# NSA value projection: last chunk, PSUM evacuation and first V staging moved behind head 0's scores

A Trainium2 kernel in raw Bass, reviewed for correctness before it was run.

## The reference

~~~python
import jax, jax.numpy as jnp
from jax import lax
import numpy as np
D_MODEL = 1024
BATCH = 1
SEQ = 512
DEPTH = 2
N_MIXERS = 2
N_RET_LAYERS = (DEPTH + 1) // 2
N_NSA_LAYERS = DEPTH // 2
D_FF = 2816
RMS_EPS = 1e-6
RET_HEADS = 4
RET_DK = D_MODEL // RET_HEADS
RET_DV = 2 * RET_DK
RET_CHUNK = 128
RET_ROPE_BASE = 10000.0
RET_IN = RET_HEADS * (2 * RET_DK + 2 * RET_DV)
NSA_HEADS = 16
NSA_GROUPS = 4
NSA_HPG = NSA_HEADS // NSA_GROUPS
NSA_DH = 64
NSA_KV = NSA_GROUPS * NSA_DH
CMP_LEN = 32
CMP_STRIDE = 16
CMP_HID = 256
SLC_LEN = 64
N_SEL = 8
WINDOW = 512
NSA_QBLOCK = 32
NSA_IN = NSA_HEADS * NSA_DH + 6 * NSA_KV + 3 * NSA_HEADS
NUM_BUCKETS = 32
MAX_DISTANCE = 128
NEG_INF = -1e30
SEL_BIG = 1e9
kernel_name = "hybrid_retention_nsa_macaron"
def rmsnorm(x, g):
    xf = x.astype(jnp.float32)
    y = xf * lax.rsqrt(jnp.mean(xf * xf, axis=-1, keepdims=True) + RMS_EPS)
    return (y * g.astype(jnp.float32)).astype(x.dtype)
def headnorm(a, g):
    af = a.astype(jnp.float32)
    return af * lax.rsqrt(jnp.mean(af * af, axis=-1, keepdims=True) + RMS_EPS) * g.astype(jnp.float32)
def swiglu_ffn(x, norm_g, w_gu, w_down):
    h = rmsnorm(x, norm_g) @ w_gu
    a, b = jnp.split(h, 2, axis=-1)
    return (jax.nn.silu(a) * b) @ w_down
def t5_bucket(dist):
    n = jnp.maximum(dist, 0)
    max_exact = NUM_BUCKETS // 2
    nf = jnp.maximum(n, max_exact).astype(jnp.float32)
    large = max_exact + (jnp.log(nf / max_exact) / np.float32(np.log(MAX_DISTANCE / max_exact))
                         * (NUM_BUCKETS - max_exact)).astype(jnp.int32)
    large = jnp.minimum(large, NUM_BUCKETS - 1)
    return jnp.where(n < max_exact, n, large)
def rotary(x, pos):
    half = x.shape[-1] // 2
    inv_freq = RET_ROPE_BASE ** (-jnp.arange(half, dtype=jnp.float32) / half)
    ang = pos[:, None] * inv_freq[None, :]
    cos, sin = jnp.cos(ang), jnp.sin(ang)
    x1, x2 = x[..., :half], x[..., half:]
    return jnp.concatenate([x1 * cos - x2 * sin, x1 * sin + x2 * cos], axis=-1)
def retention(xn, w_in, w_out):
    B, T, _ = xn.shape
    H, dk, dv, C = RET_HEADS, RET_DK, RET_DV, RET_CHUNK
    N = T // C
    h = xn @ w_in
    q, k, v, g = jnp.split(h, [H * dk, 2 * H * dk, 2 * H * dk + H * dv], axis=-1)
    q = q.reshape(B, T, H, dk).transpose(0, 2, 1, 3).astype(jnp.float32)
    k = k.reshape(B, T, H, dk).transpose(0, 2, 1, 3).astype(jnp.float32)
    v = v.reshape(B, T, H, dv).transpose(0, 2, 1, 3).astype(jnp.float32)
    pos = jnp.arange(T, dtype=jnp.float32)
    q = rotary(q, pos)
    k = rotary(k, pos) * (dk ** -0.5)
    log_gamma = jnp.log(1.0 - 2.0 ** (-5.0 - jnp.arange(H, dtype=jnp.float32)))
    i = jnp.arange(C)
    diff = i[:, None] - i[None, :]
    intra = jnp.where(diff >= 0, jnp.exp(log_gamma[:, None, None] * jnp.maximum(diff, 0)), 0.0)
    q_dec = jnp.exp(log_gamma[:, None] * (i + 1))[:, :, None]
    k_dec = jnp.exp(log_gamma[:, None] * (C - 1 - i))[:, :, None]
    chunk_dec = jnp.exp(log_gamma * C)[:, None, None]
    def to_chunks(a):
        return a.reshape(B, H, N, C, a.shape[-1]).transpose(2, 0, 1, 3, 4)
    def step(S, qkv):
        qc, kc, vc = qkv
        s = jnp.einsum('bhid,bhjd->bhij', qc, kc) * intra
        o = (jnp.einsum('bhij,bhjv->bhiv', s, vc)
             + jnp.einsum('bhid,bhdv->bhiv', qc * q_dec, S))
        S = chunk_dec * S + jnp.einsum('bhjd,bhjv->bhdv', kc * k_dec, vc)
        return S, o
    S0 = jnp.zeros((B, H, dk, dv), jnp.float32)
    _, o = lax.scan(step, S0, (to_chunks(q), to_chunks(k), to_chunks(v)))
    o = o.transpose(1, 2, 0, 3, 4).reshape(B, H, T, dv)
    o = o * lax.rsqrt(jnp.mean(o * o, axis=-1, keepdims=True) + RMS_EPS)
    o = o.transpose(0, 2, 1, 3).reshape(B, T, H * dv)
    o = jax.nn.silu(g.astype(jnp.float32)) * o
    return o.astype(xn.dtype) @ w_out
def masked_softmax(s, valid):
    p = jax.nn.softmax(jnp.where(valid, s, NEG_INF), axis=-1)
    return jnp.where(valid, p, 0.0)
def nsa(xn, w_in, w_out, q_gain, k_gain, cmp_pos, cmp_w1, cmp_w2, rel_bias):
    B, T, _ = xn.shape
    H, G, P, dh, QB = NSA_HEADS, NSA_GROUPS, NSA_HPG, NSA_DH, NSA_QBLOCK
    n_cmp = (T - CMP_LEN) // CMP_STRIDE + 1
    n_slc = T // SLC_LEN
    n_sel = min(N_SEL, n_slc)
    sizes = [H * dh] + [NSA_KV] * 6 + [3 * H]
    parts = jnp.split(xn @ w_in, list(np.cumsum(sizes)[:-1]), axis=-1)
    q_, kc_, vc_, ks_, vs_, kw_, vw_, gate_ = parts
    def heads(a, n):
        return a.reshape(B, T, n, dh).transpose(0, 2, 1, 3)
    q = headnorm(heads(q_, H), q_gain).reshape(B, G, P, T, dh)
    cidx = np.arange(n_cmp)[:, None] * CMP_STRIDE + np.arange(CMP_LEN)[None, :]
    def compress(a, j):
        blocks = a[:, :, cidx] + cmp_pos[j]
        flat = blocks.reshape(B, G, n_cmp, CMP_LEN * dh)
        return jax.nn.gelu(flat @ cmp_w1[j]) @ cmp_w2[j]
    k_cmp = headnorm(compress(heads(kc_, G), 0), k_gain[0])
    v_cmp = compress(heads(vc_, G), 1)
    k_slc = headnorm(heads(ks_, G), k_gain[1]).reshape(B, G, n_slc, SLC_LEN, dh)
    v_slc = heads(vs_, G).reshape(B, G, n_slc, SLC_LEN, dh)
    pad = ((0, 0), (0, 0), (WINDOW, 0), (0, 0))
    k_win = jnp.pad(headnorm(heads(kw_, G), k_gain[2]), pad)
    v_win = jnp.pad(heads(vw_, G), pad)
    gates = jax.nn.sigmoid(gate_.astype(jnp.float32)).reshape(B, T, 3, G, P).transpose(0, 2, 3, 4, 1)
    ci = np.arange(n_cmp) * CMP_STRIDE
    sj = np.arange(n_slc) * SLC_LEN
    overlap = jnp.asarray(((ci[:, None] < sj[None, :] + SLC_LEN) &
                           (ci[:, None] + CMP_LEN > sj[None, :])).astype(np.float32))
    cmp_end = jnp.arange(n_cmp) * CMP_STRIDE + CMP_LEN - 1
    tbl = rel_bias.astype(jnp.float32)
    tbl_hp = tbl.reshape(NUM_BUCKETS, G, P)
    tbl_g = tbl_hp.transpose(1, 0, 2)
    bi = jnp.arange(B)[:, None, None, None]
    gi = jnp.arange(G)[None, :, None, None]
    scale = dh ** -0.5
    blk_ids = jnp.arange(n_slc)
    def dense_bias(dist):
        return tbl_hp[t5_bucket(dist)].transpose(2, 3, 0, 1)
    def block(qb):
        t0 = qb * QB
        qpos = t0 + jnp.arange(QB)
        qblk = lax.dynamic_slice_in_dim(q, t0, QB, axis=3)
        gblk = lax.dynamic_slice_in_dim(gates, t0, QB, axis=4)
        s = (jnp.einsum('bgpqd,bgnd->bgpqn', qblk, k_cmp) * scale
             + dense_bias(qpos[:, None] - cmp_end[None, :]))
        p_c = masked_softmax(s, cmp_end[None, :] <= qpos[:, None])
        o_c = jnp.einsum('bgpqn,bgnd->bgpqd', p_c, v_cmp)
        imp = jnp.einsum('bgpqn,nj->bgqj', p_c, overlap)
        cur = qpos // SLC_LEN
        forced = ((blk_ids[None, :] == 0) | (blk_ids[None, :] == cur[:, None])
                  | (blk_ids[None, :] == cur[:, None] - 1))
        imp = jnp.where(forced, SEL_BIG, jnp.where(blk_ids[None, :] <= cur[:, None], imp, -SEL_BIG))
        _, sel = lax.top_k(imp, n_sel)
        ks = k_slc[bi, gi, sel].reshape(B, G, QB, n_sel * SLC_LEN, dh)
        vs = v_slc[bi, gi, sel].reshape(B, G, QB, n_sel * SLC_LEN, dh)
        kpos = (sel[..., None] * SLC_LEN + jnp.arange(SLC_LEN)).reshape(B, G, QB, n_sel * SLC_LEN)
        dist = qpos[None, None, :, None] - kpos
        bias_s = jnp.moveaxis(tbl_g[gi, t5_bucket(dist)], -1, 2)
        s = jnp.einsum('bgpqd,bgqkd->bgpqk', qblk, ks) * scale + bias_s
        p_s = masked_softmax(s, (dist >= 0)[:, :, None])
        o_s = jnp.einsum('bgpqk,bgqkd->bgpqd', p_s, vs)
        kw = lax.dynamic_slice_in_dim(k_win, t0, QB + WINDOW, axis=2)
        vw = lax.dynamic_slice_in_dim(v_win, t0, QB + WINDOW, axis=2)
        wpos = t0 - WINDOW + jnp.arange(QB + WINDOW)
        dist_w = qpos[:, None] - wpos[None, :]
        valid_w = (dist_w >= 0) & (dist_w < WINDOW) & (wpos[None, :] >= 0)
        s = jnp.einsum('bgpqd,bgkd->bgpqk', qblk, kw) * scale + dense_bias(dist_w)
        p_w = masked_softmax(s, valid_w)
        o_w = jnp.einsum('bgpqk,bgkd->bgpqd', p_w, vw)
        return (gblk[:, 0, ..., None] * o_c + gblk[:, 1, ..., None] * o_s
                + gblk[:, 2, ..., None] * o_w)
    o = lax.map(block, jnp.arange(T // QB))
    o = o.transpose(1, 0, 4, 2, 3, 5).reshape(B, T, H * dh)
    return o.astype(xn.dtype) @ w_out
def setup_inputs(seed: int = 0) -> dict:
    key = jax.random.key(seed)
    ks = jax.random.split(key, 20)
    f32 = jnp.float32
    def w(k, shape, fan_in):
        return jax.random.normal(k, shape, f32) * (fan_in ** -0.5)
    def gain(k, shape):
        return 1.0 + 0.02 * jax.random.normal(k, shape, f32)
    return {
        "x": jax.random.normal(ks[0], (BATCH, SEQ, D_MODEL), f32),
        "ffn1_norm": gain(ks[1], (DEPTH, D_MODEL)),
        "ffn1_w_gu": w(ks[2], (DEPTH, D_MODEL, 2 * D_FF), D_MODEL),
        "ffn1_w_down": w(ks[3], (DEPTH, D_FF, D_MODEL), D_FF),
        "mix_norm": gain(ks[4], (DEPTH, D_MODEL)),
        "ffn2_norm": gain(ks[5], (DEPTH, D_MODEL)),
        "ffn2_w_gu": w(ks[6], (DEPTH, D_MODEL, 2 * D_FF), D_MODEL),
        "ffn2_w_down": w(ks[7], (DEPTH, D_FF, D_MODEL), D_FF),
        "ret_w_in": w(ks[8], (N_RET_LAYERS, D_MODEL, RET_IN), D_MODEL),
        "ret_w_out": w(ks[9], (N_RET_LAYERS, RET_HEADS * RET_DV, D_MODEL), RET_HEADS * RET_DV),
        "nsa_w_in": w(ks[10], (N_NSA_LAYERS, D_MODEL, NSA_IN), D_MODEL),
        "nsa_w_out": w(ks[11], (N_NSA_LAYERS, NSA_HEADS * NSA_DH, D_MODEL), NSA_HEADS * NSA_DH),
        "nsa_q_gain": gain(ks[12], (N_NSA_LAYERS, NSA_DH)),
        "nsa_k_gain": gain(ks[13], (N_NSA_LAYERS, 3, NSA_DH)),
        "nsa_cmp_pos": 0.1 * jax.random.normal(ks[14], (N_NSA_LAYERS, 2, CMP_LEN, NSA_DH), f32),
        "nsa_cmp_w1": w(ks[15], (N_NSA_LAYERS, 2, CMP_LEN * NSA_DH, CMP_HID), CMP_LEN * NSA_DH),
        "nsa_cmp_w2": w(ks[16], (N_NSA_LAYERS, 2, CMP_HID, NSA_DH), CMP_HID),
        "rel_bias": 0.5 * jax.random.normal(ks[17], (NUM_BUCKETS, NSA_HEADS), f32),
    }
def reference(x, ffn1_norm, ffn1_w_gu, ffn1_w_down, mix_norm, ffn2_norm, ffn2_w_gu, ffn2_w_down,
              ret_w_in, ret_w_out, nsa_w_in, nsa_w_out, nsa_q_gain, nsa_k_gain,
              nsa_cmp_pos, nsa_cmp_w1, nsa_cmp_w2, rel_bias):
    for layer in range(DEPTH):
        x = x + 0.5 * swiglu_ffn(x, ffn1_norm[layer], ffn1_w_gu[layer], ffn1_w_down[layer])
        xn = rmsnorm(x, mix_norm[layer])
        j = layer // N_MIXERS
        if layer % N_MIXERS == 0:
            m = retention(xn, ret_w_in[j], ret_w_out[j])
        else:
            m = nsa(xn, nsa_w_in[j], nsa_w_out[j], nsa_q_gain[j], nsa_k_gain[j],
                    nsa_cmp_pos[j], nsa_cmp_w1[j], nsa_cmp_w2[j], rel_bias)
        x = x + m
        x = x + 0.5 * swiglu_ffn(x, ffn2_norm[layer], ffn2_w_gu[layer], ffn2_w_down[layer])
    return x
_drawn_inputs = setup_inputs
def setup_inputs(seed=0):
    import zlib
    import numpy as np
    out = dict(_drawn_inputs(seed))
    spreads = {}
    factors = {'ffn1_norm': 3.98,
     'ffn2_norm': 5.564,
     'nsa_q_gain': 53.716,
     'nsa_k_gain': 47.978,
     'mix_norm': 3.762,
     'nsa_cmp_pos': 6.994,
     'rel_bias': 38.681}
    for name, (base, spread) in spreads.items():
        noise = np.random.default_rng([zlib.crc32(name.encode()), seed]).standard_normal(out[name].shape)
        drawn = base * np.exp(spread * noise) if base else spread * noise
        out[name] = __import__('jax').numpy.asarray(drawn.astype(out[name].dtype))
    for name, factor in factors.items():
        out[name] = (out[name] * factor).astype(out[name].dtype)
    return out
~~~

## The kernel before

This version passed the check below.

Parts that the change does not touch are left out, as marked.

~~~python
from contextlib import ExitStack
import numpy as np
import concourse.bass as bass
from concourse import mybir
F32 = mybir.dt.float32
F32R = mybir.dt.float32r
ALU = mybir.AluOpType
ACT = mybir.ActivationFunctionType
P = 128
D = 1024
T = 512
KT = D // P
TT = T // P
F = 2816
FT = F // P
EPS = 1e-6
RH, DK, DV = 4, 256, 512
NH, NG, HPG, DH = 16, 4, 4, 64
CMP_LEN, CMP_STRIDE = 32, 16
NC = (T - CMP_LEN) // CMP_STRIDE + 1
NCP = NC + 1
GN = NG * NC
LP = CMP_LEN // 2
BUCKETS = 32
REL = 640
BIG = 1e30
SLOTS = 4
CW = 1024
UP, DOWN = 2 * FT, FT
C_FFN = [0, 0, 0, 0]
C_FFN[0] = 0
C_RET = C_FFN[0] + UP + DOWN
C_FFN[1] = C_RET + RH * 16
C_FFN[2] = C_FFN[1] + UP + DOWN
C_NSA = C_FFN[2] + UP + DOWN
C_NOUT = C_NSA + 28
C_FFN[3] = C_NOUT + 8
NCHUNK = C_FFN[3] + UP + DOWN
G_FFN = [2, 0, 0, 0]
G_RET = G_FFN[0] + FT
G_FFN[1] = G_RET + RH * 8
G_FFN[2] = G_FFN[1] + FT
G_NSA = G_FFN[2] + FT
G_FFN[3] = G_NSA + 10
NS, NTT = 12, 9
SLC, WIN, CMPB = 0, 1, 2
LAG = 1
V_LAG = 3
V_LEFT = NS - LAG - V_LAG
O_AT = 3
P_OFF = [0, 128, 384, 768]
PB = 1280
PW = 2 * PB + TT * NCP
# ... lines 54 to 57 left out
def trunk(nc, x_in, stream, norm_g, gate_w, cmp_w2, cmp_pos, qk_gain, rel, c_sq, c_rot, c_dec, c_rel, rel_rows, out):
    ctx = ExitStack()
    with ctx:
        def sem(name):
            return ctx.enter_context(nc.semaphore(name))
        def sb(name, shape, dt=F32, scope=ctx):
            return scope.enter_context(nc.sbuf_tensor(name, shape, dt))
# ... lines 65 to 142 left out
        HN_FREE = (3, 5, 7, 8, 9, 10)
# ... lines 144 to 149 left out
        ps = ctx.enter_context(nc.psum_tensor("ps", [P, 8, T], F32))
# ... lines 151 to 236 left out
        y_stored = sem("y_stored")
        def chunk(c0, i=None, step=0):
            if i is None:
                return c0, c0 % SLOTS, c0 // SLOTS
# ... lines 241 to 243 left out
        def _(sp):
            def load(ch):
                c, slot, turn = ch
                sp.dma_start(raw[:, slot, :], stream[c]).then_inc(raw_landed[slot], 16)
            sp.dma_start(relw[0:BUCKETS, :], rel).then_inc(rel_in, 16)
            sp.dma_start(onehot[:, :], c_rel).then_inc(rel_in, 16)
# ... lines 250 to 267 left out
            loads(SLOTS, C_RET)
            sp.wait_ge(chunk_mm, C_RET)
            sp.dma_start(rotq[:, :, :], c_rot).then_inc(ret_in, 16)
            sp.dma_start(dec[:, :, :], c_dec).then_inc(ret_in, 16)
            loads(C_RET + SLOTS, C_NSA - C_RET)
            sp.wait_ge(chunk_mm, C_NSA)
            sp.dma_start(gwf[:, :, :], gate_w).then_inc(ret_in, 16)
            sp.dma_start(pos[:, :, :], cmp_pos).then_inc(ret_in, 16)
            sp.dma_start(w2[:, :, :, :], cmp_w2).then_inc(ret_in, 16)
            loads(C_NSA + SLOTS, C_NOUT - C_NSA - SLOTS)
            sp.wait_ge(rel_stored, 16)
            sp.wait_ge(cmp_ready, 2)
            sp.wait_ge(gates_set, 1)
            def bias(h, b):
# ... lines 282 to 301 left out
        def _(pool):
            def low(ch):
                c, slot, turn = ch
                pool.wait_ge(chunk_hi, c + 1)
                nc.gpsimd.tensor_tensor(wl[:, slot, :], raw[:, slot, :], wh[:, slot, :].bitcast(F32),
                                        ALU.subtract).then_inc(chunk_lo, 1)
            def lows(c0, c1):
                n = c1 - c0
                if n >= SLOTS:
                    with pool.Fori(0, n // SLOTS) as i:
                        for k in range(SLOTS):
                            low(chunk(c0 + k, i, SLOTS))
# ... lines 314 to 316 left out
            def sum_squares(m):
                add = nc.gpsimd.tensor_tensor
                pool.wait_ge(sq_ready, m * KT + 2)
                add(acc, sq[:, 0, :], sq[:, 1, :], ALU.add).then_inc(sq_sum, 1)
                for d in range(2, KT):
                    pool.wait_ge(sq_ready, m * KT + d + 1)
                    pool.wait_ge(sq_sum, m * (KT - 1) + d - 1)
                    add(acc, acc, sq[:, d % 2, :], ALU.add).then_inc(sq_sum, 1)
            nc.gpsimd.memset(pmark[:, :], 0.0).then_inc(pool_set, 1)
            pool.wait_ge(pool_set, 1)
            ahead = SLOTS - 1
            lows(0, ahead)
# ... lines 329 to 333 left out
            def sum_outputs(h):
                pool.wait_ge(osq_ready, h * 4 + 4)
                for v in range(1, 4):
                    if v > 1:
                        pool.wait_ge(osq_sum, h * 3 + (v - 1))
                    nc.gpsimd.tensor_tensor(osq[0], osq[0], osq[v], ALU.add).then_inc(osq_sum, 1)
            with pool.Fori(0, RH - 1) as h:
                sum_outputs(h)
                for k in range(16):
                    low(chunk(C_RET + 16 + k, h, 16))
            sum_outputs(RH - 1)
            at = C_RET + 64
            for m, c0 in ((2, C_FFN[1]), (3, C_FFN[2]), (4, C_NSA)):
                lows(at, c0 + ahead)
                sum_squares(m)
                at = c0 + ahead
            lows(at, C_NOUT)
            def stage_v(g):
                src = vf[:, :, :, g, :].rearrange("p t b d -> p (t b) d")
                vv = vst[:, :, :, :].rearrange("p t b d -> p (t b) d")
                if not (isinstance(g, int) and g == 0):
                    pool.wait_ge(apv_mm, g * HPG * NTT)
                nc.gpsimd.tensor_copy(vv[:, :, 0:DH], src).then_inc(vst_half, 1)
                nc.gpsimd.tensor_copy(vcst[:, 0:DH], vcf[:, g, :]).then_inc(vst_half, 1)
                pool.wait_ge(vst_half, g * 3 + 2)
                nc.gpsimd.tensor_tensor(pmark[:, 1:2], pmark[:, 1:2], pmark[:, 1:2], ALU.mult).then_inc(vst_half, 1)
                nc.gpsimd.tensor_tensor(vv[:, :, DH:2 * DH], src, vv[:, :, 0:DH].bitcast(F32),
                                        ALU.subtract).then_inc(vst_ready, 1)
                nc.gpsimd.tensor_tensor(vcst[:, DH:2 * DH], vcf[:, g, :], vcst[:, 0:DH].bitcast(F32),
                                        ALU.subtract).then_inc(vst_ready, 1)
            pool.wait_ge(cmp_ready, 1)
            pool.wait_ge(vf_ready, TT)
            stage_v(0)
            def scale(h, hh, br):
                b = hh % 2
                pool.wait_ge(pool_set, h * 3 + (br + 1))
                pool.wait_ge(coef_ready, h * 3 + (br + 1))
                nc.gpsimd.tensor_tensor(pmark[:, 0:1], pmark[:, 0:1], pmark[:, 0:1], ALU.mult).then_inc(pool_set, 1)
                for ti in range(TT):
                    o, n = p_slice(br, ti)
                    k = br * TT + ti
                    nc.gpsimd.tensor_scalar(pr[:, b, o:o + n], pr[:, b, o:o + n], coef[:, b, k:k + 1],
                                            1.0, ALU.mult, ALU.mult).then_inc(p_scaled, 1)
            for hh in range(HPG):
                for br in range(3):
                    scale(hh, hh, br)
            with pool.Fori(1, NG) as g:
                for hh in range(HPG):
                    for br in range(3):
                        scale(g * HPG + hh, hh, br)
                        if (hh, br) == (0, WIN):
                            stage_v(g)
            lows(C_NOUT, C_FFN[3] + ahead)
            sum_squares(5)
            lows(C_FFN[3] + ahead, NCHUNK)
        @block.scalar
        def _(act):
            def high(ch, first=False):
                c, slot, turn = ch
                act.wait_ge(raw_landed[slot], turn * 16 + 16)
                if not first:
                    act.wait_ge(chunk_mm, c - (SLOTS - 1))
                nc.scalar.activation(wh[:, slot, :], raw[:, slot, :], ACT.Copy).then_inc(chunk_hi, 1)
            def after(c0, n=1, i=None, step=0):
                for c in range(c0, c0 + n):
                    if c + SLOTS < NCHUNK:
                        high(chunk(c + SLOTS, i, step))
            def square(m, d):
                if d >= 2:
                    act.wait_ge(sq_sum, m * (KT - 1) + max(1, d - 2))
                nc.scalar.activation(sq[:, d % 2, :], x[:, d, :], ACT.Square).then_inc(sq_ready, 1)
            def root(m):
                act.wait_ge(ss_mm, m + 1)
                nc.scalar.activation(std[:, 0, :], ps[:, 6, :], ACT.Sqrt, bias=eps[:, 0:1],
                                     scale=1.0 / D).then_inc(std_ready, 1)
            def norm_later(m, tiles=range(KT)):
                for d in tiles:
                    act.wait_ge(x_ready, m * KT + d + 1)
                    nc.scalar.activation(xh[:, d, :], x[:, d, :], ACT.Copy, scale=gain[:, m, d:d + 1]).then_inc(xh_ready, 1)
                    square(m, d)
            def ffn(m, following=None):
                c0, u0 = C_FFN[m], m * FT
                root((0, 2, 3, 5)[m])
                with act.Fori(0, FT // 2) as i:
                    for k in range(2):
                        after(c0 + 2 * k, 2, i, 4)
                        act.wait_ge(a_scaled, i * 2 + (u0 + k + 1))
                        nc.scalar.activation(uf[:, k, :], uf[:, k, :], ACT.Silu).then_inc(silu_ready, 1)
                if following is None:
                    wide_last(c0 + UP, FT)
                else:
# ... lines 425 to 440 left out
            act.wait_ge(consts_set, 3)
            nc.scalar.activation(amark[:, :], eps[:, :], ACT.Copy).then_inc(act_step, 1)
            act.wait_ge(act_step, 1)
            act.wait_ge(consts_in, 16 * 2)
# ... lines 445 to 448 left out
            root(1)
            def ret_qk(c0, i=None, step=0):
                after(c0, 4, i, step)
            def ret_main(h, c0, i=None, step=0):
                after(c0, 4, i, step)
                after(c0 + 4, 4, i, step)
# ... lines 455 to 463 left out
            def ret_std(h):
                act.wait_ge(oss_mm, h + 1)
                nc.scalar.activation(std[:, 0, :], ps[:, 4, :], ACT.Sqrt, bias=eps[:, 0:1],
                                     scale=1.0 / DV).then_inc(ostd_ready, 1)
            ret_qk(C_RET)
            with act.Fori(0, RH - 1) as h:
# ... lines 470 to 490 left out
            def head_std(n):
# ... lines 492 to 495 left out
                nc.scalar.activation(std[:, :, :], ps[:, b:b + 2, :], ACT.Sqrt, bias=eps[:, 0:1],
                                     scale=1.0 / DH).then_inc(hstd_ready, 1)
            def gelu(j, c):
                after(c, 4)
                act.wait_ge(chunk_mm, c + 4)
                nc.scalar.activation(gl[:, j, :, :], ps[:, 2:4, 0:GN], ACT.Gelu_apprx_tanh).then_inc(gelu_ready, 1)
            c0 = C_NSA
            after(c0, 4)
            head_sq(0, c0 + 4)
            gelu(0, c0 + 6)
            head_std(0)
            head_sq(1, c0 + 10)
            gelu(1, c0 + 12)
            head_std(1)
            head_sq(2, c0 + 16)
            head_sq(3, c0 + 18)
            head_std(2)
            head_sq(4, c0 + 20)
            head_std(3)
            head_sq(5, c0 + 22)
            head_std(4)
            act.wait_ge(gate_mm, 1)
            act.wait_ge(rcol_ready, 1)
            for i in range(TT):
                g = ps[:, 0, i * 48:(i + 1) * 48].rearrange("p (b h) -> p b h", b=3)
                nc.scalar.activation(gates[:, :, :, i].rearrange("p h b -> p b h"), g, ACT.Sigmoid,
                                     scale=rcol[:, i:i + 1]).then_inc(sig_ready, 1)
            head_std(5)
            act.wait_ge(w2_mm, 1)
            nc.scalar.activation(kct[:, 0, :], ps[0:DH, 1, 0:GN], ACT.Square).then_inc(kcsq_ready, 1)
            act.wait_ge(kcss_mm, 1)
            nc.scalar.activation(kct[:, 1, :], ps[0:DH, 3, 0:GN], ACT.Sqrt, bias=eps[0:DH, 0:1],
                                 scale=1.0 / DH).then_inc(kcstd_ready, 1)
            nc.scalar.activation(amark[:, :], eps[:, :], ACT.Exp).then_inc(act_step, 1)
            act.wait_ge(chunk_mm, C_NOUT)
            for t in range(TT):
                nc.scalar.activation(vf[:, t, :, :, :].rearrange("p b g d -> p (b g d)"), ps[:, 4 + t, :], ACT.Copy,
                                     scale=rcol[:, t:t + 1]).then_inc(vf_ready, 1)
            def exp(h, b, k):
                o, n = p_slice(k // TT, k % TT)
                act.wait_ge(sc_read, h * NS + k + 1)
                nc.scalar.activation(pr[:, b, o:o + n], pr[:, b, o:o + n], ACT.Exp, bias=mn[:, b, k:k + 1],
                                     scale=-1.0, accum_out=rsum[:, b, k:k + 1]).then_inc(exp_done, 1)
            def pt_high(h, hh, k):
                act.wait_ge(pt_mm, h * NTT + k + 1)
                if not (isinstance(h, int) and h == 0 and k < 3):
                    act.wait_ge(apv_mm, h * NTT + k - 2)
                np_, n = (NCP, T) if k == 8 else (P, T - P * (k % 4))
                nc.scalar.activation(pth[k % 3][0:np_, 0:n], ps[0:np_, 3 + k % 3, 0:n], ACT.Copy).then_inc(pt_hi, 1)
            def o_high(h, tile, hh):
                s = DH * (hh % 2)
                act.wait_ge(apv_mm, (h + 1) * NTT)
                nc.scalar.activation(xh[s:s + DH, tile, :], ps[0:DH, 6 + hh % 2, :], ACT.Copy).then_inc(o_half, 1)
            def step_of(h, hh, g, more=True):
                for k in range(NS):
                    if LAG <= k < LAG + NTT:
                        pt_high(h, hh, k - LAG)
                    if k == O_AT and not (isinstance(h, int) and h == 0):
                        o_high(h - 1, g * 2 + (hh - 1) // 2, (hh + 1) % 2)
                    if more:
                        exp(h + 1, (hh + 1) % 2, k)
                    elif k in (2, 4, 6, 8):
                        high(chunk(C_NOUT + k // 2 - 1))
            for k in range(NS):
                exp(0, 0, k)
            for hh in range(HPG):
                step_of(hh, hh, 0)
            with act.Fori(1, NG - 1) as g4:
                for hh in range(HPG):
                    step_of(g4 * HPG + hh, hh, g4)
            for hh in range(HPG):
                step_of(NH - HPG + hh, hh, NG - 1, more=hh < HPG - 1)
            o_high(NH - 1, NH // 2 - 1, HPG - 1)
            after(C_NOUT, 7)
            norm_later(5)
            after(C_NOUT + 7)
            ffn(3)
            for n in (0, 1, 2, 3, 5, 7):
                act.wait_ge(y_mm, n + 1)
                q, t = n // 4, n % 4
                nc.scalar.activation(xin[:, t, q * T:(q + 1) * T], ps[:, n, :], ACT.Copy).then_inc(y_rest, 1)
        @block.tensor
        def _(pe):
            mm = nc.tensor.matmul
            def tall(g, parity, chunks, moving, n=T, kpc=4, ready=None):
                last_k = kpc * len(chunks) - 1
                pe.wait_ge(pair_free, g - 1)
                for ci, (c, slot, turn) in enumerate(chunks):
                    pe.wait_ge(chunk_lo, c + 1)
                    for r in range(kpc):
                        k = ci * kpc + r
                        if ready is not None:
                            ready(k)
                        hi, lo = moving(k)
                        for ab in range(2):
                            col = r * 2 * P + ab * P
                            o = ps[:, 2 * parity + ab, 0:n]
                            w_h, w_l = wh[:, slot, col:col + P], wl[:, slot, col:col + P]
                            mm(o, w_h, hi, start=k == 0, stop=False)
                            mm(o, w_h, lo, start=False, stop=False)
                            last = mm(o, w_l, hi, start=False, stop=k == last_k)
                    last.then_inc(chunk_mm, 1)
            def from_x(k):
                return xh[:, k, :], xl[:, k, :]
            def natural(chunks, ready=None):
                for ci, (c, slot, turn) in enumerate(chunks):
                    pe.wait_ge(chunk_lo, c + 1)
                    for r in range(2):
                        k = 2 * ci + r
                        w_h, w_l = wh[:, slot, r * T:(r + 1) * T], wl[:, slot, r * T:(r + 1) * T]
                        for t in range(TT):
                            o = ps[:, 4 + t, :]
                            x_h, x_l = xh[:, k, t * P:(t + 1) * P], xl[:, k, t * P:(t + 1) * P]
                            mm(o, x_h, w_h, start=k == 0, stop=False)
                            mm(o, x_h, w_l, start=False, stop=False)
                            last = mm(o, x_l, w_h, start=False, stop=k == KT - 1)
                    last.then_inc(chunk_mm, 1)
            def wide_chunk(ch, f_h, f_l, order, start, stop):
                c, slot, turn = ch
                pe.wait_ge(chunk_lo, c + 1)
                for d in order:
                    w_h, w_l = wh[:, slot, d * P:(d + 1) * P], wl[:, slot, d * P:(d + 1) * P]
                    mm(ps[:, d, :], w_h, f_h, start=start, stop=False)
                    mm(ps[:, d, :], w_h, f_l, start=False, stop=False)
                    last = mm(ps[:, d, :], w_l, f_h, start=False, stop=stop)
                    if stop and d < KT - 1:
                        last.then_inc(down_mm, 1)
                last.then_inc(chunk_mm, 1)
            def norm(m):
                pe.wait_ge(sq_sum, (m + 1) * (KT - 1))
                mm(ps[:, 6, :], ones[:, :], std[:, 1, :], start=True, stop=True).then_inc(ss_mm, 1)
            def ffn(m):
                c0, g0, u0 = C_FFN[m], G_FFN[m], m * FT
                nm = (0, 2, 3, 5)[m]
                tall(g0, 0, [chunk(c0), chunk(c0 + 1)], from_x, ready=lambda kt: pe.wait_ge(xn_ready, nm * KT + kt + 1))
                norm(nm)
                tall(g0 + 1, 1, [chunk(c0 + 2), chunk(c0 + 3)], from_x)
# ... lines 633 to 636 left out
                pe.wait_ge(u_ready, u0 + 1)
                first = list(range(4, 8)) + list(range(4))
                c, slot, turn = chunk(cd)
                pe.wait_ge(chunk_lo, c + 1)
                for d in first:
                    if d == 0:
                        pe.wait_ge(pair_free, g0 + FT)
                    w_h, w_l = wh[:, slot, d * P:(d + 1) * P], wl[:, slot, d * P:(d + 1) * P]
                    mm(ps[:, d, :], w_h, uh[:, 0, :], start=True, stop=False)
                    mm(ps[:, d, :], w_h, ul[:, 0, :], start=False, stop=False)
                    last = mm(ps[:, d, :], w_l, uh[:, 0, :], start=False, stop=False)
                last.then_inc(chunk_mm, 1)
                n = (FT - 2) // 4
                with pe.Fori(0, n) as i:
# ... lines 651 to 672 left out
            ffn(0)
            def ret_qk_q(g, c0, i=None, step=0, ready=None):
                tall(g, 0, [chunk(c0, i, step), chunk(c0 + 1, i, step)], from_x, ready=ready)
            def ret_qk_k(g, c0, i=None, step=0):
                tall(g, 1, [chunk(c0, i, step), chunk(c0 + 1, i, step)], from_x)
            def ret_main(h, g0, c0, i=None, step=0):
                natural([chunk(c0 + k, i, step) for k in range(4)])
                pe.wait_ge(qk_ready, h * 2 + 2)
# ... lines 681 to 705 left out
            def ret_ss(h):
                pe.wait_ge(on_ready, h * 4 + 4)
                pe.wait_ge(osq_sum, h * 3 + 3)
                mm(ps[:, 4, :], ones[:, :], osq[0], start=True, stop=True).then_inc(oss_mm, 1)
            def ret_out(h, g0, c0, i=None, step=0, ks=range(4), ready=None):
                for k in ks:
                    tall(g0 + k, k % 2, [chunk(c0 + k, i, step)], lambda v: (onh[:, v, :], onl[:, v, :]), ready=ready)
            ret_qk_q(G_RET, C_RET, ready=lambda kt: pe.wait_ge(xn_ready, KT + kt + 1))
            norm(1)
            ret_qk_k(G_RET + 1, C_RET + 2)
# ... lines 716 to 725 left out
            ret_main(RH - 1, g, C_RET + 52)
            ret_out(RH - 1, g + 2, C_RET + 60, ks=[0], ready=lambda v: pe.wait_ge(on_ready, (RH - 1) * 4 + v + 1))
            ret_ss(RH - 1)
            ret_out(RH - 1, g + 2, C_RET + 60, ks=[1, 2, 3])
            ffn(1)
            ffn(2)
            def pair(n, c, ready=None):
                tall(G_NSA + n, n % 2, [chunk(C_NSA + c), chunk(C_NSA + c + 1)], from_x, ready=ready)
            def head_ss(n):
# ... lines 735 to 741 left out
            def compress(j, n, c):
                pe.wait_ge(uc_ready, j + 1)
                tall(G_NSA + n, n % 2, [chunk(C_NSA + c + k) for k in range(4)],
                     lambda l2: (uch[:, l2 * GN:(l2 + 1) * GN], ucl[:, l2 * GN:(l2 + 1) * GN]), n=GN)
            pair(0, 0, ready=lambda kt: pe.wait_ge(xn_ready, 4 * KT + kt + 1))
            norm(4)
            pair(1, 2)
# ... lines 749 to 765 left out
            head_ss(4)
            pe.wait_ge(gw_ready, 1)
            pe.wait_ge(pair_free, G_NSA + 9)
            for t in range(TT):
                for k in range(KT):
                    o = ps[:, 0, t * 48:(t + 1) * 48]
                    x_h, x_l = xh[:, k, t * P:(t + 1) * P], xl[:, k, t * P:(t + 1) * P]
                    mm(o, x_h, gwh[:, k, :], start=k == 0, stop=False)
                    mm(o, x_h, gwl[:, k, :], start=False, stop=False)
                    last = mm(o, x_l, gwh[:, k, :], start=False, stop=k == KT - 1)
            last.then_inc(gate_mm, 1)
            pe.wait_ge(gelu_ready, 2)
            for g in range(NG):
                for t in range(2):
                    mm(ps[0:NC, 1, P + g * DH:P + (g + 1) * DH], gl[:, 1, t, g * NC:(g + 1) * NC], w2[:, 1, t, :],
                       start=t == 0, stop=t == 1)
            for t in range(2):
                last = mm(ps[0:DH, 1, 0:GN], w2[:, 0, t, :], gl[:, 0, t, :], start=t == 0, stop=t == 1)
            last.then_inc(w2_mm, 1)
            head_ss(5)
            pe.wait_ge(hstd_ready, 6)
            pe.wait_ge(kcsq_ready, 1)
            pe.wait_ge(pair_free, G_NSA + 10)
            mm(ps[0:DH, 3, 0:GN], ones[0:DH, 0:DH], kct[:, 0, :], start=True, stop=True).then_inc(kcss_mm, 1)
            natural([chunk(C_NSA + 24 + k) for k in range(4)])
            def score(h, g, b, k):
                br, ti = k // TT, k % TT
                if not (isinstance(h, int) and h == 0 and k < 3):
                    pe.wait_ge(sc_read, h * NS + (k - 2))
                q = qs[:, b, ti * P:(ti + 1) * P]
                n = p_slice(br, ti)[1]
                if br == CMPB:
                    n += 1
                    m_h, m_l = kch[:, g, 0:n], kcl[:, g, 0:n]
                else:
                    m_h, m_l = kh[:, br, g, 0:n], kl[:, br, g, 0:n]
                o = ps[:, k % 3, 0:n]
                mm(o, q, m_h, start=True, stop=False)
                mm(o, q, m_l, start=False, stop=True).then_inc(sc_mm, 1)
            def turn(h, hh, k):
                b = hh % 2
                if not (isinstance(h, int) and h == 0 and k < 3):
                    pe.wait_ge(pt_ready, h * NTT + (k - 2))
                for ti in range(0 if k == 8 else k % 4, TT):
                    po = p_slice(CMPB if k == 8 else k // 4, ti)[0]
                    if k == 8:
                        last = nc.tensor.transpose(ps[0:NCP, 3 + k % 3, ti * P:(ti + 1) * P],
                                                   pr[:, b, po:po + NCP], ident)
                    else:
# ... lines 815 to 830 left out
            def step_of(h, hh, g, more=True):
                if more:
                    pe.wait_ge(qs_ready, h + 2)
                for k in range(NS):
                    if more:
                        score(h + 1, g + (hh + 1) // HPG, (hh + 1) % 2, k)
                    t = k - LAG
                    if 0 <= t < NTT:
                        if t % 4 == 0:
                            pe.wait_ge(p_scaled, h * NS + (t + 4))
                        turn(h, hh, t)
                    if t == 0 and not (isinstance(h, int) and h == 0):
                        for v in range(V_LEFT, NTT):
                            values(h - 1, (hh + 3) % HPG, v)
                    if t == V_LAG:
                        if hh == 0:
                            pe.wait_ge(vst_ready, g * 2 + 2)
                        if not (isinstance(h, int) and h < 2):
                            pe.wait_ge(o_ready, h - 1)
                    if 0 <= t - V_LAG < NTT:
                        values(h, hh, t - V_LAG)
            pe.wait_ge(cmp_ready, 3)
            pe.wait_ge(qs_ready, 1)
            for k in range(NS):
                score(0, 0, 0, k)
            for hh in range(HPG):
                step_of(hh, hh, 0)
            with pe.Fori(1, NG - 1) as g4:
                for hh in range(HPG):
                    step_of(g4 * HPG + hh, hh, g4)
            for hh in range(HPG):
                step_of(NH - HPG + hh, hh, NG - 1, more=hh < HPG - 1)
            for v in range(V_LEFT, NTT):
                values(NH - 1, HPG - 1, v)
            pe.wait_ge(sc_read, NH * NS)
            for f in range(8):
                pe.wait_ge(o_ready, NH if f == 0 else 2 * f + 2)
                wide_chunk(chunk(C_NOUT + f), xh[:, f, :], xl[:, f, :], range(KT), f == 0, f == 7)
            ffn(3)
            def turn_back(t, ds):
                for d in ds:
                    last = nc.tensor.transpose(ps[:, 4 * (d // 4) + t, d % 4 * P:(d % 4 + 1) * P],
                                               x[:, d, t * P:(t + 1) * P], ident)
                return last
            pe.wait_ge(x_ready, 7 * KT - 4)
            for t in range(TT):
                turn_back(t, range(4)).then_inc(y_mm, 1)
            pe.wait_ge(x_ready, 7 * KT - 1)
            for t in range(3):
                turn_back(t, range(4, 7))
# ... lines 881 to 885 left out
        def _(dve):
            V = nc.vector
            class Steps:
                n, i, per, start = 0, None, 0, 0
                def __call__(self, ins):
                    self.add(ins)
# ... lines 892 to 895 left out
                def wait(self, but=0):
                    n = self.n - but
                    dve.wait_ge(dve_step, n if self.i is None else self.i * self.per + n)
                def loop(self, i, per, first=0):
                    self.i, self.per, self.start = i, per, self.n
                    self.n -= first * per
                def end(self, count, first=0):
                    assert self.n + first * self.per - self.start == self.per, (self.n + first * self.per - self.start, self.per)
                    self.i, self.n = None, self.start + self.per * count
            step = Steps()
            def split(hi, lo, src):
# ... lines 907 to 911 left out
            def gained_low(m, d):
                dve.wait_ge(xh_ready, m * KT + d + 1)
                V.scalar_tensor_tensor(xl[:, d, :], x[:, d, :], gain[:, m, d:d + 1], xh[:, d, :].bitcast(F32),
                                       ALU.mult, ALU.subtract).then_inc(xn_ready, 1)
            def residual(n, c_last, scale, m=None):
                for d in range(KT):
                    if d < KT - 1:
                        dve.wait_ge(down_mm, n * (KT - 1) + d + 1)
                    else:
                        dve.wait_ge(chunk_mm, c_last + 1)
                    V.scalar_tensor_tensor(x[:, d, :], ps[:, d, :], scale, x[:, d, :], ALU.mult,
                                           ALU.add).then_inc(x_ready, 1)
                    if m is not None and d:
                        gained_low(m, d - 1)
                if m is not None:
                    gained_low(m, KT - 1)
            def ffn(m, after=None):
                c0, u0 = C_FFN[m], m * FT
                invert((0, 2, 3, 5)[m])
                with dve.Fori(0, FT // 2) as i:
                    step.loop(i, 4)
                    for k in range(2):
                        f = i * 2 + k
                        dve.wait_ge(chunk_mm, i * 4 + (c0 + 2 * k + 2))
                        V.tensor_tensor(uf[:, k, :], ps[:, 2 * k, :], std[:, 0, :], ALU.mult).then_inc(a_scaled, 1)
                        V.tensor_tensor(bf[:, k, :], ps[:, 2 * k + 1, :], std[:, 0, :], ALU.mult).then_inc(pair_free, 1)
# ... lines 938 to 966 left out
            def rotate(h, c_end, which):
                b = 2 * which
                rot = (rotq, rotk)[which]
                dve.wait_ge(chunk_mm, c_end)
                V.tensor_tensor(rt[:, 0, :], ps[:, b, :], rot[:, 0, :], ALU.mult)
                V.tensor_tensor(rt[:, 1, :], ps[:, b + 1, :], rot[:, 1, :], ALU.mult)
# ... lines 973 to 977 left out
            def ret_values(t):
                step(V.tensor_copy(vh[:, t, :], ps[:, 4 + t, :]))
                return V.tensor_tensor(vl[:, t, :], ps[:, 4 + t, :], vh[:, t, :].bitcast(F32), ALU.subtract)
            def ret_main(h, c0, g0, i=None, n=0):
                dve.wait_ge(chunk_mm, chunk(c0, i, 16)[0] + 4)
                ret_values(0)
                for j in range(TT):
# ... lines 985 to 994 left out
                for k in range(2):
                    b = 2 * k
                    dve.wait_ge(chunk_mm, chunk(c0, i, 16)[0] + (6 + b))
                    V.tensor_tensor(sx[:, b:b + 2, :], ps[:, b:b + 2, :], twice(rn), ALU.mult).then_inc(pair_free, 1)
                    dve.wait_ge(pair_free, g0 + (k + 1))
# ... lines 1000 to 1016 left out
            def ret_invert(h):
                dve.wait_ge(ostd_ready, h + 1)
                step(V.reciprocal(std[:, 0, :], std[:, 0, :]))
            def ret_residual(c0, i=None, last=False):
                for k in range(4):
                    b = 2 * (k % 2)
                    dve.wait_ge(chunk_mm, chunk(c0 + k, i, 16)[0] + 1)
                    step(V.tensor_tensor(rt[:, b:b + 2, :], ps[:, b:b + 2, :], twice(std[:, 0, :]), ALU.mult))
                    ins = V.tensor_tensor(x[:, 2 * k:2 * k + 2, :], x[:, 2 * k:2 * k + 2, :], rt[:, b:b + 2, :], ALU.add)
# ... lines 1026 to 1060 left out
            def inputs(j):
                dve.wait_ge(chunk_mm, C_NSA + 2 * j + 2)
                for g in range(NG):
                    for par in range(2):
# ... lines 1065 to 1085 left out
            def head_copy(n):
                b = (0, 0, 0, 2, 0, 2)[n]
                dve.wait_ge(chunk_mm, C_NSA + (6, 12, 18, 20, 22, 24)[n])
                V.tensor_tensor(hpair[n], ps[:, b:b + 2, :], twice(nrn), ALU.mult).then_inc(pair_free, 1)
            def head_norm(n):
# ... lines 1091 to 1118 left out
            dve.wait_ge(r_turned, 1)
            V.tensor_copy(rcol[:, :], ps[:, 7, :].rearrange("p (i q) -> p i q", i=TT)[:, :, 0]).then_inc(rcol_ready, 1)
            hidden_out(0)
            blocks(1)
# ... lines 1123 to 1137 left out
            gm = gates[:, :, CMPB, 0]
            V.tensor_scalar(gm, gm, rowmask, None, ALU.mult).then_inc(gates_set, 1)
            dve.wait_ge(hn_ready, 6)
            step(V.tensor_copy(qs[0:DH, 0, :], qn[0:DH, 0, :]))
# ... lines 1142 to 1157 left out
            for half in (0, DH):
                step(V.tensor_tensor(kcl[half:half + DH, :, 0:NC], ksrc, kch[0:DH, :, 0:NC].bitcast(F32), ALU.subtract))
            V.memset(mark[:, 0:1], 0.0).then_inc(cmp_ready, 1)
            for b in range(2):
                V.memset(pr[:, b, 2 * PB:PW], 0.0).then_inc(cmp_ready, 1)
            def stage_q(h, tile, hh, b, half):
                s = DH * (hh % 2)
# ... lines 1165 to 1171 left out
            def read_score(h, b, k):
# ... lines 1173 to 1179 left out
                V.tensor_tensor_reduce(out=pr[:, b, o:o + n], in0=ps[:, k % 3, 0:n], in1=bias, scale=1.0,
                                       scalar=3e38, op0=ALU.add, op1=ALU.min,
                                       accum_out=mn[:, b, k:k + 1]).then_inc(sc_read, 1)
            def coefficients(h, b, br, half):
                k = br * TT
                if half == 0:
# ... lines 1186 to 1201 left out
            def step_of(h, hh, g, more=True):
# ... lines 1203 to 1206 left out
                for k in range(NS):
# ... lines 1208 to 1219 left out
                    if k in (7, 8) and not last_q:
                        n = hh + 2
                        stage_q(h + 2, g * 2 + n // 2, n % 2, n % 2, k - 7)
            dve.wait_ge(cmp_ready, 3)
            dve.wait_ge(bias_landed[0], 16)
            for k in range(NS):
# ... lines 1226 to 1276 left out
def kernel(**inputs):
# ... lines 1278 to 1302 left out
    arrays = {
# ... lines 1304 to 1309 left out
        "qk_gain": np.tile(np.stack(gains, 1), (2, 1)),
# ... lines 1311 to 1315 left out
    args = {k: nc.dram_tensor(k, v.shape, mybir.dt.from_np(v.dtype), kind="ExternalInput").ap() for k, v in arrays.items()}
    rel_rows = nc.dram_tensor("rel_rows", (NH, REL), F32, kind="Internal").ap()
    out = nc.dram_tensor("out", (T, D), F32, kind="ExternalOutput").ap()
# ... lines 1319 to 1322 left out
~~~

## The change

The change starts the attention pipeline earlier. TensorE keeps three of the four value-projection chunks in place, issues head 0's twelve score matmul pairs, and only then runs the last chunk, continuing the accumulation in banks 4 to 7 through `natural(..., first=3)`. ScalarE likewise does head 0's exponentials before it evacuates the values into `vf`. GpSimd stages group 0's V after head 0's window scaling, the same place that `stage_v(g)` has for later groups.

~~~diff
--- before.py
+++ after.py
@@ -360,11 +360,8 @@
                 nc.gpsimd.tensor_tensor(vv[:, :, DH:2 * DH], src, vv[:, :, 0:DH].bitcast(F32),
                                         ALU.subtract).then_inc(vst_ready, 1)
                 nc.gpsimd.tensor_tensor(vcst[:, DH:2 * DH], vcf[:, g, :], vcst[:, 0:DH].bitcast(F32),
                                         ALU.subtract).then_inc(vst_ready, 1)
-            pool.wait_ge(cmp_ready, 1)
-            pool.wait_ge(vf_ready, TT)
-            stage_v(0)
             def scale(h, hh, br):
                 b = hh % 2
                 pool.wait_ge(pool_set, h * 3 + (br + 1))
                 pool.wait_ge(coef_ready, h * 3 + (br + 1))
@@ -376,8 +373,12 @@
                                             1.0, ALU.mult, ALU.mult).then_inc(p_scaled, 1)
             for hh in range(HPG):
                 for br in range(3):
                     scale(hh, hh, br)
+                    if (hh, br) == (0, WIN):
+                        pool.wait_ge(cmp_ready, 1)
+                        pool.wait_ge(vf_ready, TT)
+                        stage_v(0)
             with pool.Fori(1, NG) as g:
                 for hh in range(HPG):
                     for br in range(3):
                         scale(g * HPG + hh, hh, br)
@@ -526,12 +527,8 @@
             act.wait_ge(kcss_mm, 1)
             nc.scalar.activation(kct[:, 1, :], ps[0:DH, 3, 0:GN], ACT.Sqrt, bias=eps[0:DH, 0:1],
                                  scale=1.0 / DH).then_inc(kcstd_ready, 1)
             nc.scalar.activation(amark[:, :], eps[:, :], ACT.Exp).then_inc(act_step, 1)
-            act.wait_ge(chunk_mm, C_NOUT)
-            for t in range(TT):
-                nc.scalar.activation(vf[:, t, :, :, :].rearrange("p b g d -> p (b g d)"), ps[:, 4 + t, :], ACT.Copy,
-                                     scale=rcol[:, t:t + 1]).then_inc(vf_ready, 1)
             def exp(h, b, k):
                 o, n = p_slice(k // TT, k % TT)
                 act.wait_ge(sc_read, h * NS + k + 1)
                 nc.scalar.activation(pr[:, b, o:o + n], pr[:, b, o:o + n], ACT.Exp, bias=mn[:, b, k:k + 1],
@@ -557,8 +554,12 @@
                     elif k in (2, 4, 6, 8):
                         high(chunk(C_NOUT + k // 2 - 1))
             for k in range(NS):
                 exp(0, 0, k)
+            act.wait_ge(chunk_mm, C_NOUT)
+            for t in range(TT):
+                nc.scalar.activation(vf[:, t, :, :, :].rearrange("p b g d -> p (b g d)"), ps[:, 4 + t, :], ACT.Copy,
+                                     scale=rcol[:, t:t + 1]).then_inc(vf_ready, 1)
             for hh in range(HPG):
                 step_of(hh, hh, 0)
             with act.Fori(1, NG - 1) as g4:
                 for hh in range(HPG):
@@ -596,10 +597,10 @@
                             last = mm(o, w_l, hi, start=False, stop=k == last_k)
                     last.then_inc(chunk_mm, 1)
             def from_x(k):
                 return xh[:, k, :], xl[:, k, :]
-            def natural(chunks, ready=None):
-                for ci, (c, slot, turn) in enumerate(chunks):
+            def natural(chunks, first=0):
+                for ci, (c, slot, turn) in enumerate(chunks, first):
                     pe.wait_ge(chunk_lo, c + 1)
                     for r in range(2):
                         k = 2 * ci + r
                         w_h, w_l = wh[:, slot, r * T:(r + 1) * T], wl[:, slot, r * T:(r + 1) * T]
@@ -786,9 +787,9 @@
             pe.wait_ge(hstd_ready, 6)
             pe.wait_ge(kcsq_ready, 1)
             pe.wait_ge(pair_free, G_NSA + 10)
             mm(ps[0:DH, 3, 0:GN], ones[0:DH, 0:DH], kct[:, 0, :], start=True, stop=True).then_inc(kcss_mm, 1)
-            natural([chunk(C_NSA + 24 + k) for k in range(4)])
+            natural([chunk(C_NSA + 24 + k) for k in range(3)])
             def score(h, g, b, k):
                 br, ti = k // TT, k % TT
                 if not (isinstance(h, int) and h == 0 and k < 3):
                     pe.wait_ge(sc_read, h * NS + (k - 2))
@@ -852,8 +853,9 @@
             pe.wait_ge(cmp_ready, 3)
             pe.wait_ge(qs_ready, 1)
             for k in range(NS):
                 score(0, 0, 0, k)
+            natural([chunk(C_NSA + 27)], first=3)
             for hh in range(HPG):
                 step_of(hh, hh, 0)
             with pe.Fori(1, NG - 1) as g4:
                 for hh in range(HPG):
~~~

## The check

The check is the build for the chip, then a run in the instruction-level simulator with its race detector on. The run must end, and the outputs must be finite and agree with the reference within bounds. The ways it can end:

A. it passes
B. a data race: two accesses to the same memory (SBUF, PSUM or DRAM) that nothing orders, a PSUM bank conflict among them
C. a semaphore race: a wait that different increments can meet, or an increment or clear that is not ordered with a wait and can change what the wait sees
D. deadlock or hang: instructions wait on each other for ever, whether the build finds the cycle, the simulator stops, or the run times out
E. NaN or inf turns up in an output or on the way
F. wrong values: finite, but they differ from the reference by more than the check allows
G. a read of memory that was never written or still holds another tile's data, or an access out of bounds
H. the build refuses the kernel: no space, an operand or instruction that the hardware rules do not allow, or a check of the builder such as low-precision accumulation
I. the chip stops the program with an error

## The review, before the run

**PSUM banks 4 and 5 (highest risk).** `natural` accumulates the values in `ps[:, 4 + t, :]`, banks 4 to 7. ScalarE reads them in the moved loop, `nc.scalar.activation(vf[:, t, ...], ps[:, 4 + t, :], ACT.Copy, ...)`. The next writer of banks 4 and 5 is `turn`, which transposes into `ps[..., 3 + k % 3, ...]`: turn 0 takes bank 3, turn 1 takes bank 4 and turn 2 takes bank 5.

For head 0, `turn` skips its own guard: `if not (isinstance(h, int) and h == 0 and k < 3)`. The only wait directly in front of `turn` on this path is `pe.wait_ge(p_scaled, h * NS + (t + 4))`, which is `p_scaled >= 4` at t = 0.

Before the change that was enough. GpSimd ran `pool.wait_ge(vf_ready, TT)` ahead of every `scale`, so any `p_scaled` increment implied that all four copies had finished. The copies also preceded head 0's exponentials on ScalarE.

After the change both links are gone. The first four `p_scaled` increments come from `scale(0, 0, SLC)`. It needs `coef_ready >= 1`, which rests on head 0's exponentials, and those now precede the copies on ScalarE. GpSimd waits for `vf_ready` only after `scale(0, 0, WIN)`.

TensorE's waits from the last `natural` chunk to turn 2 are:
- `qs_ready >= 2`.
- Scores (1,0) to (1,3): `sc_read` 10, 11, 12 and 13. The 13th is DVE reading head 1's first score.
- `p_scaled >= 4`.

None of these needs a ScalarE event after the copies. Turn 3 is the first to wait, on `pt_ready >= 1`, and `vst_ready >= 2` comes after it. The writes to banks 4 and 5 are therefore unordered with ScalarE's reads of t = 0 and t = 1. The Trainium skill's "PSUM — Partial Sum Buffer" says that a TensorE write and a ScalarE read on one bank and quadrant at once is a collision. This place deserves the least trust.

**Banks 6 and 7.** `values(0, ...)` starts at t = 3 behind `pe.wait_ge(vst_ready, g * 2 + 2)`. `stage_v(0)` increments that after `vf_ready` reaches 4. Safe.

**Split accumulation.** `enumerate(chunks, first)` gives k = 0..5, then 6 and 7. `start` fires at 0 only and `stop` at 7 only. The scores in between use banks 0 to 2, so they clear no bits in banks 4 to 7. The dropped `ready` argument was not used in the body. Safe.

**Chunk counts.** The last chunk needs `chunk_lo >= C_NSA + 28`. `lows(at, C_NOUT)` supplies it before any scaling, and ScalarE's matching `high` calls precede head 0's exponentials. `chunk_mm` reaches `C_NOUT` in the same order. Safe.

**Deadlock.** Head 0's scores need only DVE reads, which do not need `vf` in the shown code. ScalarE finishes the twelve exponentials, then waits for a TensorE chunk that depends on none of ScalarE's later work. Staging between WIN and CMPB matches the order used for groups 1 to 3. A hidden DVE wait on `C_NOUT` would hang, but none is visible.

**Operands still in use.** The last chunk reads `xh`, `xl`, `wh` and `wl`. `o_high` overwrites `xh` only after `apv_mm`, which TensorE reaches later. The C_NOUT `high` calls come at the last head. Safe.

**GpSimd counters.** `vst_half` for g = 0 still waits for 2, and `vst_ready` still ends at 2. `stage_v` touches `pmark[:, 1:2]` and `scale` touches `pmark[:, 0:1]`. Safe.

**Numerics and shapes.** The same products are summed in the same order, and no shape changes.

A: 9%, B: 81%, C: 1%, D: 4%, E: 1%, F: 2%, G: 1%, H: 1%, I: 0%

Forecast: B

## The result

The version failed with a data race.

~~~text
PsumBankConflict: PSUM bank conflict (core 0): Activation READ(ps) and the earlier PE WRITE(ps) both use PSUM bank 4, partitions 0-31, and nothing orders them: the earlier instruction is PE instruction #7451 and engine Activation is only synchronized with PE instructions through #7438. Two engines may not access one 2048-byte PSUM bank within the same 32-partition quadrant at the same time, reads included and whether or not their bytes overlap (here partitions 0-127 on PE and 0-127 on Activation): the bank is one single-ported RAM per partition and the hardware does not arbitrate. On trn2 the NEFF runs to completion and NRT reports TRAINIUM_NC_ERROR_TYPE_PSUM_COLLISION (NRT_EXEC_COMPLETED_WITH_ERR, code 1004), a colliding read can return corrupted data and a colliding Activation or DVE write is mostly dropped; measured for every pairing of a PE write, an Activation read or write and a DVE read or write in one block, clean across quadrants and across banks. Order the two with a semaphore wait, or put them on different banks. (neuron-cc's scheduler fences such pairs, in a pass concourse does not run; Tile serializes the accesses to each PSUM bank.)
Prior Instruction I-6248 :  PE Matmult out=[dt.float32@ps_set+2304:[[4096, 128], [1, 128]]] in=[dt.float32@csq_set:[[257, 128], [1, 128]], dt.float32@pr_set+896:[[5376, 128], [1, 128]]] start_tensor_calc=True stop_tensor_calc=True is_transpose=True tile_size=(128, 128) tile_position=(0, 0)  update:S[pt_mm]++1
Current Instruction I-1809 : ACT Activation wait:S[chunk_mm]>=290 out=[dt.float32@vf_set:[[2048, 128], [1, 512]]] in=[dt.float32@ps_set+2048:[[4096, 128], [1, 512]], 0, dt.float32@rcol_set:[[4, 128], [1, 1]], 0] func=ActivationFunctionType.Copy  update:S[vf_ready]++1
~~~

## The repair

A later version passed the same check. Against the failing version:

~~~diff
--- before.py
+++ after.py
@@ -849,18 +849,19 @@
                         if not (isinstance(h, int) and h < 2):
                             pe.wait_ge(o_ready, h - 1)
                     if 0 <= t - V_LAG < NTT:
                         values(h, hh, t - V_LAG)
             pe.wait_ge(cmp_ready, 3)
             pe.wait_ge(qs_ready, 1)
             for k in range(NS):
                 score(0, 0, 0, k)
             natural([chunk(C_NSA + 27)], first=3)
+            pe.wait_ge(vf_ready, TT)
             for hh in range(HPG):
                 step_of(hh, hh, 0)
             with pe.Fori(1, NG - 1) as g4:
                 for hh in range(HPG):
                     step_of(g4 * HPG + hh, hh, g4)
             for hh in range(HPG):
                 step_of(NH - HPG + hh, hh, NG - 1, more=hh < HPG - 1)
             for v in range(V_LEFT, NTT):
                 values(NH - 1, HPG - 1, v)
~~~

## Why

**The fault.** After the change, nothing orders TensorE's first head 0 transposes into PSUM bank 4, those of turn 1, with ScalarE's read of the value projection in that bank.

`natural` leaves the values of token tile t in `ps[:, 4 + t, :]`. ScalarE copies them out with `nc.scalar.activation(vf[:, t, ...], ps[:, 4 + t, :], ACT.Copy, ...)`. The transposes write `ps[..., 3 + k % 3, ...]`, so turn 1 writes bank 4. For head 0's first three turns the guard in `turn` is skipped: `if not (isinstance(h, int) and h == 0 and k < 3)`.

**What ordered them before.** GpSimd ran `pool.wait_ge(vf_ready, TT)` before any `scale`. TensorE's `pe.wait_ge(p_scaled, h * NS + (t + 4))` therefore implied that all four copies were done. The change moves that wait behind `scale(0, 0, WIN)`. It also moves the copies behind head 0's twelve exponentials. The four `p_scaled` increments that turn 0 needs now come from `scale(0, 0, SLC)`, before GpSimd looks at `vf_ready`.

**The message, by the numbers.**
- `C_NOUT` is 66 + 64 + 66 + 66 + 28 = 290. The wait `chunk_mm >= 290` in the message is the one in front of the moved copies.
- The read starts at element 2048 = 4 × 512. That is bank 4, the copy for t = 0.
- The write starts at element 2304 = 2048 + 256, in the same bank. Its source is `pr` + 896 = `P_OFF[3]` + 128, in buffer 0. This fits turn 1 at ti = 3, the last of turn 1's three transposes, and that one increments `pt_mm`.
- ScalarE is synchronised with TensorE only through #7438. From there to #7451 are 13 instructions. Code order after the last `natural` matmul gives two score matmuls for (1,0), two for (1,1), four transposes for turn 0, two for (1,2) and three for turn 1. The sum is 13, if waits are not numbered.

Up to that point TensorE waits on `qs_ready >= 2`, on `sc_read` 10, 11 and 12, and on `p_scaled >= 4`. The checker found that none of these orders the transpose with the copy. It reports the write as the earlier access, so in this run the copy came to bank 4 after turn 1, whose three transposes cover 384 of the bank's 512 columns.

**The repair.** The single added line, `pe.wait_ge(vf_ready, TT)`, stands between the last `natural` chunk and head 0's `step_of`. `vf_ready` reaches 4 only when all four copies have finished, so every attention transpose now follows all four copies out of banks 4 to 7. It is a real ordering and cures the race. It closes no cycle. ScalarE's copies need head 0's scores and the last chunk, and TensorE issues both before this wait. All of the reordering stays, and the later version passed.

**Not settled.** The message names one conflict. Turn 2 and the t = 1 copy share bank 5. Between turn 1 and turn 2 TensorE also waits for `sc_read >= 13`, and the DVE lines behind that count are left out. Whether bank 5 would also have been reported is not shown. The repair covers it either way. The same wait placed just before turn 1 would let head 1's first scores start sooner; not run.

## On a chip

It can fail there too, depending on timing. By the Trainium skill's "PSUM — Partial Sum Buffer", a TensorE write and a ScalarE read at the same time on one bank and quadrant raise `PSUM_COLLISION`: the run completes with status 1004 and the read can return wrong data. Even without an overlap in time, the code lets turn 1's transposes overwrite up to 384 of the 512 columns of token tile 0's values before ScalarE copies them, and `vf` would then hold scaled probabilities there with no error raised.

## The review in hindsight

The forecast and its cause were right. The deciding step was to ask what had ordered the unguarded first transposes before the change. The answer was GpSimd's `pool.wait_ge(vf_ready, TT)`, reached through `p_scaled`, and the review then saw that `scale(0, 0, SLC)` now runs ahead of that wait. The bank arithmetic, turn 1 on bank 4 against the t = 0 copy, is exactly the pair in the message.

One claim went a little further than the evidence. "None of these needs a ScalarE event after the copies" includes the wait for `sc_read` 13 in front of turn 2, and the DVE code behind that count is not printed. The run confirms bank 4 only.

The later version passed with the split accumulation and the chunk counts as they were, and with one more wait it still had no cycle. Its added wait also covers banks 6 and 7, so that run does not test the `vst_ready` argument alone; that argument rests on the code.

## What to carry to other kernels

When a wait is moved later on one engine, list what other engines drew from it: a semaphore incremented after that wait may have carried its ordering to an engine that never names it. A first-trip exemption such as `h == 0 and k < 3` rests on some other ordering, so find that ordering and check that it survives the move. In PSUM, make the check per bank, and put a direct wait on the reader's completion semaphore in front of the next writer.
